# A change to a kernel

A Trainium2 kernel in raw Bass for eight cores. Each change is traced through the code before it is run; then its result is given, and at the end why.

## The inputs

From the reference program:

~~~python
D_MODEL = 1024
BATCH = 1
SEQ = 512
DEPTH = 1
BRANCH_WIDTH = D_MODEL // 2
A_DK = 64
A_DV = 2 * A_DK
A_HEADS = BRANCH_WIDTH // A_DV
A_QK = A_HEADS * 2 * A_DK
B_DK = 64
B_DV = 64
B_HEADS = BRANCH_WIDTH // B_DV
B_GROUPS = 2
B_HPG = B_HEADS // B_GROUPS
CMP_LEN = 32
CMP_STRIDE = 16
SLC_LEN = 64
SLC_TOPK = 16
WIN = 512
PHI_HIDDEN = 256
N_NSA_BRANCH = 3
C_WIDTH = BRANCH_WIDTH
C_WINDOWS = (2, 4, 8, 16)
C_GROUPS = len(C_WINDOWS)
C_GDIM = C_WIDTH // C_GROUPS
N_BRANCH = 3
Q_BLOCK = 128
EPS = 1e-6
NEG_INF = -1e30
BIG = 1e30
SPLIT_SIZES = (A_QK, A_QK, BRANCH_WIDTH, BRANCH_WIDTH,
               B_HEADS * B_DK, N_NSA_BRANCH * 2 * B_GROUPS * B_DK,
               B_HEADS * N_NSA_BRANCH, BRANCH_WIDTH,
               C_WIDTH, C_WIDTH,
               N_BRANCH * D_MODEL)
N_IN = sum(SPLIT_SIZES)
kernel_name = 'hybrid_diff_nsa_pool_block'
_drawn_inputs = setup_inputs
def setup_inputs(seed: int = 0) -> dict:
    key = jax.random.key(seed)
    ks = jax.random.split(key, 20)
    L, D = DEPTH, D_MODEL
    nrm = lambda k, shape, s: jax.random.normal(k, shape, jnp.float32) * s
    return {
        'x': nrm(ks[0], (BATCH, SEQ, D), 1.0),
        'norm_g': 1.0 + nrm(ks[1], (L, D), 0.1),
        'w_in': nrm(ks[2], (L, D, N_IN), D ** -0.5),
        'a_q_g': 1.0 + nrm(ks[3], (L, A_DK), 0.1),
        'a_k_g': 1.0 + nrm(ks[4], (L, A_DK), 0.1),
        'a_lam': nrm(ks[5], (L, 4, A_DK), 0.1),
        'a_subln_g': 1.0 + nrm(ks[6], (L, A_DV), 0.1),
        'b_q_g': 1.0 + nrm(ks[7], (L, B_DK), 0.1),
        'b_k_g': 1.0 + nrm(ks[8], (L, N_NSA_BRANCH, B_DK), 0.1),
        'b_cmp_pos': nrm(ks[9], (L, 2, CMP_LEN, B_DK), 0.1),
        'b_phi_w1': nrm(ks[10], (L, 2, CMP_LEN * B_DK, PHI_HIDDEN), (CMP_LEN * B_DK) ** -0.5),
        'b_phi_w2': nrm(ks[11], (L, 2, PHI_HIDDEN, B_DK), PHI_HIDDEN ** -0.5),
        'c_w': nrm(ks[12], (L, C_GROUPS, C_GDIM, C_GDIM), C_GDIM ** -0.5),
        'c_scale': 1.0 + nrm(ks[13], (L, C_WIDTH), 0.1),
        'w_branch': nrm(ks[14], (L, N_BRANCH, BRANCH_WIDTH, D), BRANCH_WIDTH ** -0.5),
        'w_out': nrm(ks[15], (L, D, D), D ** -0.5),
    }
def setup_inputs(seed=0):
    import zlib
    import numpy as np
    out = dict(_drawn_inputs(seed))
    spreads = {}
    factors = {'a_lam': 17.954, 'b_q_g': 8.0, 'b_k_g': 8.0, 'b_cmp_pos': 6.185, 'a_k_g': 2.889}
    for name, (base, spread) in spreads.items():
        noise = np.random.default_rng([zlib.crc32(name.encode()), seed]).standard_normal(out[name].shape)
        drawn = base * np.exp(spread * noise) if base else spread * noise
        out[name] = __import__('jax').numpy.asarray(drawn.astype(out[name].dtype))
    for name, factor in factors.items():
        out[name] = (out[name] * factor).astype(out[name].dtype)
    return out
~~~

## The kernel

This version passes the check below. Parts that the changes do not touch are left out, as marked.

~~~python
import math
from contextlib import ExitStack
import numpy as np
import concourse.bass as bass
from concourse import mybir
F32, F32R, BF16 = mybir.dt.float32, mybir.dt.float32r, mybir.dt.bfloat16
ALU, ACT, AX = mybir.AluOpType, mybir.ActivationFunctionType, mybir.AxisListType
P = 128
NCORES = 8
EPS, NEG = 1e-6, -1e30
G, HALO = 2, 16
CMP_STRIDE = 16
LAM_INIT = 0.8 - 0.6 * math.exp(-0.3 * 0)
WINDOWS = (2, 4, 8, 16)
STREAM = """sw.0 sw.1 bq.0 bq.1 ag.0 ag.1 aq.0 aq.1 cmp.0 bg.0 bg.1 cg.0 ak.0 cg.1 mg0.0 mg0.1 mg0.2 ak.1 mg0.3 ph.0 ph.1 ph.2 ph.3
    mg1.0 av.0 mg1.1 mg1.2 mg1.3 cu.0 av.1 cu.1 mg2.0 mg2.1 mg2.2 mg2.3 wb2.0 wb2.1 wb1.0 wb1.1 wb0.0 wb0.1 wo.0 wo.1 wo.2 wo.3""".split()
ITEM = 2048
SCHEDULE = """
    x 0, split sw 0, x 1, split sw 1, x 2, split sw 2, x 3, split sw 3, kv sw 0, x 4, x 5, split sw 4, kv sw 1, x 6, x 7, split sw 5,
    kv sw 2, ownh, ssq 0, ssum 0, split sw 6, kv sw 3, ssq 1, ssum 1, split sw 7, kv sw 4, consts, kv sw 5, own bq.0, sums,
    kv sw 6, osum, own bq.1, qs bq, kv sw 7, rdiag, kd sw 0, ks sw 0, own ag.0, qn bq, kd sw 1, ks sw 1, kn sw 0, bbg, kd sw 2, ks sw 2, kn sw 1,
    qtr bq, kd sw 3, ks sw 3, drain bbg, qtd bq, gates, own ag.1, kn sw 2, drain ag, split cmp 0, kn sw 3, own aq.0, gate ag, ktr sw 0, ktd sw 0,
    own aq.1, split cmp 1, qs aq, cmp 0, ktr sw 1, ktd sw 1, qn aq, split cmp 2, cmp 1, rrow, own bg.0, split cmp 3,
    sc 4, mx 4, cmp 2, split ak 0, ps 4, own bg.1, drain bg, qtr aq, qtd aq, cmp 3, split ak 1, pt 4, ptd 4, sc 5, mx 5, own cg.0,
    cmpd 0, cmpd 1, gate bg, split ak 2, ps 5, own cg.1, kv ak 0, drain cg, split ak 3, pt 5, ptd 5, sc 6, mx 6, xb 0, xb 1, gate cg, kv ak 1, ps 6,
    own mg0.0, pt 6, ptd 6, sc 7, mx 7, split ak 4, gtr bg, kv ak 2, ps 7, own mg0.1, own mg0.2, pt 7, ptd 7, split ak 5, sc 8, mx 8,
    kv ak 3, ps 8, own mg0.3, drain mg0, pv 0, drain pv0, split ak 6, own ph.0, pt 8, ptd 8, sc 9, mx 9, kv ak 4, ps 9, split ak 7,
    own ph.1, pt 9, ptd 9, sc 10, mx 10, kv ak 5, ps 10, own ph.2, pt 10, ptd 10, sc 11, mx 11, late, own ph.3, drain ph, split av 0, kv ak 6,
    ps 11, own mg1.0, htr, pt 11, ptd 11, split av 1, kv ak 7, phi2, kd ak 0, ks ak 0, own mg1.1, kd ak 1, ks ak 1,
    kd ak 2, kn ak 0, ks ak 2, pv 1, drain pv1, kd ak 3, kn ak 1, ks ak 3, split av 2, own mg1.2, kctr, kv av 0, kn ak 2, ktr ak 0, ktd ak 0,
    split av 3, kn ak 3, csc, kv av 1, cps, ktr ak 1, ktd ak 1, own mg1.3, drain mg1, split av 4, kv av 2, cpt, ktr ak 2, ktd ak 2,
    own cu.0, pv 2, drain pv2, split av 5, kv av 3, ktr ak 3, ktd ak 3, own cu.1, drain cu, split av 6, kv av 4, sc 0, mx 0, gtr cg, ps 0, pool,
    drain pool, split av 7, kv av 5, pt 0, ptd 0, sc 1, mx 1, cw, drain cw, ps 1, own mg2.0, kv av 6, pt 1, ptd 1, sc 2, mx 2, ps 2,
    own mg2.1, kv av 7, pt 2, ptd 2, sc 3, mx 3, ps 3, kd av 0, kd av 1, own mg2.2, kd av 2, kd av 3, own mg2.3, drain mg2, pt 3, ptd 3,
    own wb2.0, pva, own wb2.1, oas, merge 2, oan, own wb1.0, own wb1.1, otr, otd, merge 1,
    own wb0.0, merge0 0, own wb0.1, mtr 0, merge0 1, own wo.0, mtr 1, own wo.1, own wo.2, final 0, own wo.3, final 1
"""
NCONST = 8 + 1 + 32 + 4
def hybrid_trunk(nc, xc, wst, misc_in, late_in, xr_in, out):
    D, SEQ = xc.shape[1] // 512 * 128, 512
    NT, NK, Q, DK = SEQ // P, D // P, out.shape[0], 64
    QH = Q + HALO
    BW = D // 2
    AH = BW // (2 * DK)
    BH = BW // DK
    HPG = BH // G
    CP = SEQ // CMP_STRIDE
    NCMP = CP - 1
    CMP_LEN = 2 * CMP_STRIDE
    LP = CMP_LEN // 2
    HID, NH = 256, 2
    NG = 3 * HPG
    HB = BW // 2
    NSLOT, NUNIT = 7, 4
    UNIT = 512
    NROWS = 12 * DK
    def parse(text):
        return tuple(int(w) if w.isdigit() else w for w in text.split())
    steps = [parse(t) for t in SCHEDULE.split(",")]
    steps = [s if len(s) > 1 else s + (0,) for s in steps]
    def chunk_of(name):
        return name.split(".")[0]
    KV = ("sw", "cmp", "ak", "av")
    OWN = [n for n in STREAM if chunk_of(n) not in KV]
    assert OWN == [s[1] for s in steps if s[0] == "own"]
    SPLITS = [s[1:] for s in steps if s[0] == "split"]
    kv_steps = [s[1:] if s[0] == "kv" else ("cmp", s[1]) for s in steps if s[0] in ("kv", "cmp")]
    assert SPLITS == kv_steps
    kv_tiles = [(c, t) for c in KV for t in range(2 if c == "cmp" else NT)]
    LAST = {"sw": 7, "cmp": 3, "ak": 7, "av": 7}
    k_tiles = [("sw", t) for t in range(NT)] + [("ak", t) for t in range(NT)]
    chunks = []
    for s in steps:
        c = {"own": lambda: chunk_of(s[1]), "pv": lambda: f"pv{s[1]}"}.get(s[0], lambda: s[0])()
        if s[0] in ("own", "bbg", "pv", "pva", "pool", "cw") and c not in chunks:
            chunks.append(c)
    SMALL = [c for c in chunks if c in ("bbg", "pva", "pool", "cw") or c[:2] == "pv"]
    TANHS = [s[1] for s in steps if s[0] == "drain" and s[1] in ("ag", "bg", "cg", "ph")]
    MGS = [s[1] for s in steps if s[0] == "drain" and s[1][:2] == "mg"]
    def drains_dve():
        for s in steps:
            if s[0] == "qn":
                yield s[1]
            elif s[0] == "drain" and s[1] in ("ph", "cw", "pv0", "pv1", "pv2"):
                yield s[1]
            elif s[0] == "oan":
                yield "pva"
            elif s[0] == "merge":
                yield f"wb{s[1]}"
            elif s[0] == "merge0" and s[1] == 1:
                yield "wb0"
    DVE_DRAINED = list(drains_dve())
    sq_jobs = [("k",) + s[1:] if s[0] == "ks" else s for s in steps if s[0] in ("ks", "qs", "oas")]
    assert [j[1:] for j in sq_jobs if j[0] == "k"] == [s[1:] for s in steps if s[0] == "kd" and s[1] != "av"]
    assert [s[1:] for s in steps if s[0] == "kn"] == k_tiles
    TR_KINDS = ("osum", "sums", "rrow", "ktr", "qtr", "pt", "gtr", "otr", "htr", "phi2", "kctr", "cpt", "mtr")
    tr_jobs = [s for s in steps if s[0] in TR_KINDS]
# ... lines 98 to 101 left out
    units = [("A", h, h, h) for h in range(AH)] + [("S", a, AH + a, 0) for a in range(HPG)] + \
# ... lines 103 to 105 left out
    with ctx:
        def sem(name):
            return ctx.enter_context(nc.semaphore(name))
        def sb(name, shape, dt, c=ctx):
            return c.enter_context(nc.sbuf_tensor(name, shape, dt))
        ring = sb("ring", [P, NSLOT, ITEM], F32)
        kv_hi, kv_lo = sb("kv_hi", [P, NUNIT, UNIT], F32R), sb("kv_lo", [P, NUNIT, UNIT], F32R)
        early = ExitStack()
        KB_hi, KB_lo = sb("KB_hi", [P, 2, SEQ], F32R, early), sb("KB_lo", [P, 2, SEQ], F32R, early)
        early.close()
        early = ExitStack()
        late = sb("late_sb", [P, 4 * P + 4 * Q], F32, early)
        pT, oC, oBg = (sb(n, [P, 4, Q], F32, early) for n in ("pT", "oC", "oBg"))
        acc = sb("acc", [P, BW], F32, early)
        early.close()
        sb("all_of_KB", [P, 4 * SEQ], F32)
        early = ExitStack()
        kn = sb("kn", [P, NT * BW], F32, early)
        early.close()
        vA, vB = sb("vA", [P, NT, BW], F32), sb("vB", [P, NT, 2, P], F32)
        Q_hi, Q_lo = sb("Q_hi", [P, AH + HPG, P], F32R), sb("Q_lo", [P, AH + HPG, P], F32R)
        ho = sb("ho", [P, NK, QH], F32)
        Pr = sb("Pr", [P, 2, SEQ], F32)
        sqk = sb("sqk", [P, 2, BW], F32)
        rall = sb("rall", [P, SEQ], F32)
        S = [sb(f"S_{b}", [P, BW], F32) for b in range(3)]
        U = sb("U", [QH, BW], F32)
# ... lines 133 to 145 left out
        early = ExitStack()
        xall = sb("xall", [P, NK, SEQ], F32, early)
        early.close()
        T2 = sb("T2", [P, 2, G, SEQ], F32)
        X = sb("X", [P, LP, 2, G * CP], F32)
        early = ExitStack()
        WT = sb("WT", [P, AH, NT, Q], F32, early)
        early.close()
        PT = sb("PT", [P, NT, HPG, P], F32)
        early = ExitStack()
        misc = sb("misc_sb", [P, misc_in.shape[1]], F32, early)
# ... lines 157 to 161 left out
        early = ExitStack()
        xr, y_, mT = sb("xr_sb", [P, BW], F32, early), sb("y_", [P, BW], F32, early), sb("mT", [P, NK, Q], F32, early)
        oA = sb("oA", [P, 4, Q], F32, early)
        early.close()
        hT_hi, hT_lo = sb("hT_hi", [P, NK, SEQ], F32R), sb("hT_lo", [P, NK, SEQ], F32R)
        PS = ctx.enter_context(nc.psum_tensor("PS", [P, 8, 512], F32))
        B_OWN, B_SC, B_TR = 4, 6, 7
# ... lines 169 to 188 left out
        gcol, qp, pos, cs = cin[:, 0:NK], cin[:, NK:NK + 1], cin[:, NK + 1:NK + 1 + 2 * LP], cin[:, NK + 1 + 2 * LP:]
        cw, band = late[:, 0:4 * P], late[:, 4 * P:4 * P + 4 * Q]
        def col(a, n=1):
            return st[:, a:a + n]
        rt, ro, r80, mt, mo, m80, e2, e2o, hro = col(0, 4), col(4), col(5), col(6, 4), col(10), col(11), col(12, 4), col(16), col(17)
# ... lines 194 to 197 left out
        PARTS = [(0, 1), (1, 2), (2, 4), (4, 6), (6, 8)]
        def part(k):
            return [i for i, (a, b) in enumerate(PARTS) if a <= k < b][0]
# ... lines 201 to 204 left out
        misc_done, late_done, xr_done, stored = sem("misc_done"), sem("late_done"), sem("xr_done"), sem("stored")
        pool_consts, pool_first, dve_consts = sem("pool_consts"), sem("pool_first"), sem("dve_consts")
        hT_hi_done, hT_lo_done, hi_done, lo_done, used_kv = (sem(n) for n in ("hT_hi_done", "hT_lo_done", "hi_done", "lo_done", "used_kv"))
        ho_done, sqo_done, sso_done, mo_done, ro_done = (sem(n) for n in ("ho_done", "sqo_done", "sso_done", "mo_done", "ro_done"))
        sqx_done, ssum_done, mt_done, rt_done, diag_done, rrow_done = (sem(n) for n in (
            "sqx_done", "ssum_done", "mt_done", "rt_done", "diag_done", "rrow_done"))
        kv_made, k_copied, kn_done, va_done, t2_half, t2_done = (sem(n) for n in ("kv_made", "k_copied", "kn_done", "va_done", "t2_half", "t2_done"))
        sq_done, ss_done, rk_done = sem("sq_done"), sem("ss_done"), sem("rk_done")
        tr_made, tr_hi, tr_free = sem("tr_made"), sem("tr_hi"), sem("tr_free")
        used_own, small_made, dve_drained = sem("used_own"), sem("small_made"), sem("dve_drained")
# ... lines 215 to 222 left out
        def linker(eng, s):
            n = [0]
            def link(ins):
                n[0] += 1
                ins.then_inc(s, 1)
                eng.wait_ge(s, n[0])
            return link
        def slot_of(name):
            return STREAM.index(name) % NSLOT
        def wait_loaded(eng, name):
            n = STREAM.index(name)
            eng.wait_ge(ring_in[n % NSLOT], 16 * (n // NSLOT + (0 if n % NSLOT < 2 else 1)))
        def wait_own(eng, name):
            eng.wait_ge(used_own, OWN.index(name) + 1)
        def last_item(c):
            return [n for n in OWN if chunk_of(n) == c][-1]
        def wait_made(eng, c):
            if c in SMALL:
                eng.wait_ge(small_made, SMALL.index(c) + 1)
            else:
                wait_own(eng, last_item(c))
        TAIL_BANK = {"wb2": 2, "wb1": 3, "wb0": 0, "wo": 1}
        ALTERNATING = [c for c in chunks if c not in TAIL_BANK]
        def own_bank(c):
            if c in TAIL_BANK:
                return PS[:, TAIL_BANK[c], :]
            return PS[:, B_OWN + ALTERNATING.index(c) % 2, :]
        def wait_own_bank(eng, c):
            if c in TAIL_BANK:
                eng.wait_ge(va_done, NT)
            elif ALTERNATING.index(c) >= 2:
                wait_drained(eng, ALTERNATING[ALTERNATING.index(c) - 2])
        def half_bank(c, h):
            return (own_bank(c) if h == 0 else PS[:, B_OWN + (0 if c == "wb0" else 1), :])[:, 0:HB]
        def wait_drained(eng, c):
            if c in ("ag", "bg", "cg"):
                eng.wait_ge(th_made, TANHS.index(c) + 1)
            elif c in MGS:
                eng.wait_ge(mg_done, MGS.index(c) + 1)
            elif c == "cu":
                eng.wait_ge(u_done, 1)
            elif c == "bbg":
                eng.wait_ge(g3_tanh, 1)
            elif c == "pool":
                eng.wait_ge(pT_done, 1)
            else:
                eng.wait_ge(dve_drained, DVE_DRAINED.index(c) + 1)
        def raw_of(c, k):
            per = 4
            name = f"{c}.{k // per}"
            return name, ring[:, slot_of(name), (k % per) * UNIT:(k % per + 1) * UNIT]
        def unit(c, k):
            return SPLITS.index((c, k))
        def wait_unit_used(eng, u):
            c, k = SPLITS[u]
            if k == LAST[c]:
                eng.wait_ge(kv_made, kv_tiles.index((c, 1 if c == "cmp" else NT - 1)) + 1)
            else:
                eng.wait_ge(used_kv, len([1 for c_, k_ in SPLITS[:u + 1] if k_ != LAST[c_]]))
        def wait_kv_made(eng, c, t):
            eng.wait_ge(kv_made, kv_tiles.index((c, t)) + 1)
        def wait_kn(eng, c, t):
            eng.wait_ge(kn_done, k_tiles.index((c, t)) + 1)
        def wait_copied(eng, c, t):
            eng.wait_ge(k_copied, k_tiles.index((c, t)) + 1)
        def kn_of(c, t):
            n = BW if c == "ak" else HB
            return kn[:, t * n:(t + 1) * n]
        KV_ALL = len(kv_tiles)
        def wait_bank_free(eng, c, t):
            if c == "cmp" or (c == "ak" and t >= 2):
                wait_copied(eng, "sw", t)
            elif c == "ak":
                eng.wait_ge(t2_half, t + 1)
            elif c == "av":
                wait_copied(eng, "ak", t)
        tr_bank = PS[:, B_TR, :]
        def wait_tr_made(eng, job):
            eng.wait_ge(tr_made, tr_jobs.index(job) + 1)
        def wait_tr_free(eng, job):
            if tr_jobs.index(job):
                eng.wait_ge(tr_free, tr_jobs.index(job))
        def wait_tr_drained(eng, job):
            eng.wait_ge(tr_free, tr_jobs.index(job) + 1)
        def free_tr(ins):
            ins.then_inc(tr_free, 1)
        def wait_hi(eng, job):
            eng.wait_ge(tr_hi, hi_jobs.index(job) + 1)
        def halves(v):
            return v[:, 0:4 * Q].rearrange("p (j m q) -> p m j q", j=2, m=2)
        def four(v):
            return v.rearrange("p (m j) q -> p m j q", m=2)
        def bc(v, shape):
            while len(v.shape) < len(shape):
                v = v.unsqueeze(len(v.shape))
            return v.broadcast_to(shape)
        def blocks_of(eng, c):
            for g in range(G):
                b = T2[:, c, g, :]
                src = bass.AP(b.tensor, b.offset, [list(b.ap[0]), [2, LP], [CMP_STRIDE, NCMP]])
                ins = eng.tensor_tensor(X[:, :, c, g * CP:g * CP + NCMP], src,
                                        bc(pos[:, c * LP:(c + 1) * LP], [P, LP, NCMP]), ALU.add)
            return ins
        def store(eng, n, h):
            eng.dma_start(out[:, n * BW + h * HB:n * BW + (h + 1) * HB], acc[n * Q:(n + 1) * Q, h * HB:(h + 1) * HB]).then_inc(stored, 16)
        block = ctx.enter_context(nc.Block())
        @block.sync
        def _(sp):
            def x_part(i):
                a, b = PARTS[i]
                sp.dma_start(xall[:, a:b, :].rearrange("p k t -> p (k t)"), xc[:, NCONST + a * SEQ:NCONST + b * SEQ]).then_inc(x_in[i], 16)
            def sw_part(i):
                a, b = PARTS[i]
                r = slice((a % 4) * UNIT, (a % 4 + b - a) * UNIT)
                sp.dma_start(ring[:, a // 4, r], wst[a // 4, :, r]).then_inc(sw_in[i], 16)
# ... lines 338 to 341 left out
            for n, name in enumerate(STREAM):
                if n < 2:
                    continue
                if n >= NSLOT:
                    was = STREAM[n - NSLOT]
                    c = chunk_of(was)
                    if c in KV:
                        sp.wait_ge(lo_done, unit(c, 4 * int(was.split(".")[1]) + 3) + 1)
                    else:
                        wait_own(sp, was)
                sp.dma_start(ring[:, n % NSLOT, :], wst[n]).then_inc(ring_in[n % NSLOT], 16)
            for h in range(2):
                sp.wait_ge(out_done, h + 1)
                store(sp, 0, h)
            sp.wait_ge(stored, 16 * 4)
        @block.gpsimd
        def _(pool):
# ... lines 359 to 373 left out
            def power(dst, src, scale, add):
                link(pool.tensor_scalar(dst, src, scale, add, ALU.mult, ALU.add))
                return pool.tensor_tensor(dst, dst, half_pow[0:dst.shape[0], :].broadcast_to(list(dst.shape)), ALU.pow)
# ... lines 377 to 432 left out
        def _(act):
# ... lines 434 to 437 left out
            for step in steps:
# ... lines 439 to 468 left out
                elif kind == "kd":
                    t = step[2]
                    wait_kv_made(act, a, t)
                    bank = PS[:, t, :]
                    act.wait_ge(rt_done, 1)
                    if a == "av":
                        wait_tr_made(act, ("ktr", "ak", NT - 1))
                        if t == NT - 1:
                            act.dma_start(xr[:, :], xr_in).then_inc(xr_done, 16)
                        act.activation(vA[:, t, :], bank, ACT.Copy, scale=rt[:, t:t + 1]).then_inc(va_done, 1)
                        continue
                    j = sq_jobs.index(("k",) + step[1:])
                    parts = bank.rearrange("p (b v n) -> p b v n", b=2, v=2)
                    k_ = kn_of(a, t)
# ... lines 483 to 485 left out
                    else:
                        wait_tr_made(act, ("ktr", "sw", 1))
                        ins = act.activation(k_, bank, ACT.Copy)
                    ins.then_inc(k_copied, 1)
                    wait_copied(act, a, t)
                    if j >= 2:
                        act.wait_ge(ss_done, j - 1)
                    act.activation(sqk[:, j % 2, 0:k_.shape[1]], k_, ACT.Square).then_inc(sq_done, 1)
                elif kind == "qs":
                    wait_made(act, a)
                    j = sq_jobs.index(step)
                    if j >= 2:
                        act.wait_ge(ss_done, j - 1)
                    act.activation(sqk[:, j % 2, 0:HB], own_bank(a)[:, 0:HB], ACT.Square).then_inc(sq_done, 1)
                elif kind == "oas":
                    wait_made(act, "pva")
                    j = sq_jobs.index(step)
                    if j >= 2:
                        act.wait_ge(ss_done, j - 1)
                    act.activation(sqk[:, j % 2, 0:HB], own_bank("pva")[:, 0:HB], ACT.Square).then_inc(sq_done, 1)
                elif kind == "ktd":
                    job = ("ktr",) + step[1:]
                    wait_tr_made(act, job)
                    t = step[2]
                    if a == "ak":
                        act.activation(KA_hi[:, :, t * P:(t + 1) * P], tr_bank.rearrange("p (b s) -> p b s", b=AH), ACT.Copy).then_inc(tr_hi, 1)
                    else:
                        act.activation(KB_hi[:, :, 2 * t * P:2 * (t + 1) * P].rearrange("p b (t s) -> p t b s", t=2),
# ... lines 514 to 564 left out
                elif kind == "ptd":
                    job = ("pt", a)
                    wait_tr_made(act, job)
                    if units[a][0] == "A":
                        if a == 0:
                            wait_made(act, "pv1")
                        free_tr(act.activation(WT[:, a, :, :], tr_bank[:, 0:NT * Q].rearrange("p (k q) -> p k q", k=NT), ACT.Copy))
                    else:
                        if units[a][0] == "W":
                            wait_made(act, "pv0")
                        free_tr(act.activation(PT[:, :, units[a][1], :], tr_bank.rearrange("p (k q) -> p k q", k=NT), ACT.Copy))
# ... lines 576 to 625 left out
        def _(dve):
            link = linker(dve, dve_link)
            def low(dst, src, hi):
                return dve.tensor_tensor(dst, src, hi.bitcast(F32), ALU.subtract)
            for step in steps:
# ... lines 631 to 731 left out
                    src = halves(tr_bank)
                    low(four(Q_lo[0:Q, u0:u0 + 4, 0:Q]), src[0:Q], four(Q_hi[0:Q, u0:u0 + 4, 0:Q]))
                    free_tr(low(four(Q_lo[Q:2 * Q, u0:u0 + 4, Q:2 * Q]), src[Q:2 * Q], four(Q_hi[Q:2 * Q, u0:u0 + 4, Q:2 * Q])))
                elif kind == "gates":
                    v = G3[:, :, :].rearrange("p a j -> p (a j)")
                    dve.wait_ge(g3_tanh, 1)
                    link(dve.tensor_scalar(v, v, 1.0, 0.5, ALU.add, ALU.mult))
# ... lines 739 to 787 left out
                elif kind == "oan":
                    j = sq_jobs.index(("oas", 0))
                    dve.wait_ge(rk_done, j + 1)
                    t = y_[:, 0:HB]
                    dve.wait_ge(kv_made, KV_ALL)
                    link(dve.tensor_tensor(t.rearrange("p (h d) -> p h d", h=2), own_bank("pva")[:, 0:HB].rearrange("p (h d) -> p h d", h=2),
                                           bc(rk[:, j % 4, 0:2], [P, 2, 2 * DK]), ALU.mult))
                    dve.sem_inc(dve_drained, 1)
                    link(dve.tensor_tensor(zag[:, :], zag[:, :], t, ALU.mult))
# ... lines 797 to 846 left out
                    link(dve.scalar_tensor_tensor(y_[:, h], S[0][:, h], 1.0, half_bank("wb0", a), ALU.add, ALU.mult))
# ... lines 848 to 856 left out
                    dve.tensor_tensor(acc[:, h], half_bank("wo", a), xr[:, h], ALU.add).then_inc(out_done, 1)
        @block.tensor
        def _(pe):
            pe.wait_ge(pool_consts, 1)
            def rows_(n):
                return slice(n * Q, (n + 1) * Q)
            def own_piece(name):
# ... lines 864 to 892 left out
                    for k in range(4 * i, 4 * i + 4):
                        o = (k % 4) * BW
                        ins = pe.matmul(bank[0:QH, :], ho[:, k, :], w[:, o:o + BW], start=k == 0, stop=k == NK - 1)
                elif c in ("wb1", "wb2"):
                    for k in range(2 * i, 2 * i + 2):
                        for n in range(2):
                            o = (k % 2) * D + n * BW
# ... lines 900 to 932 left out
            def small_bank(c):
                wait_own_bank(pe, c)
                return own_bank(c)
            def three(o, s, m, start, stop):
                pe.matmul(o, s[0], m[0], start=start, stop=False)
                pe.matmul(o, s[0], m[1], start=False, stop=False)
                return pe.matmul(o, s[1], m[0], start=False, stop=stop)
            def transposes(step, views):
                wait_tr_free(pe, step)
                for i, v in enumerate(views):
                    n = v.shape[0]
                    ins = pe.transpose(tr_bank[0:v.shape[1], i * n:(i + 1) * n], v, ident[0:n, 0:n])
                ins.then_inc(tr_made, 1)
            def blocks(z, n):
                return [z[:, i * P:(i + 1) * P] for i in range(n)]
            for step in steps:
# ... lines 949 to 1050 left out
                elif kind == "pv":
# ... lines 1052 to 1058 left out
                    else:
                        wait_tr_drained(pe, ("cpt", 0))
                        for g in range(G):
                            ins = pe.matmul(bank[rows_(g), 0:HB].rearrange("p (a q) -> p a q", a=HPG), Vrep[:, rows_(g)],
                                            PTc[:, :, rows_(g)], start=True, stop=True)
                    ins.then_inc(small_made, 1)
                elif kind == "pva":
                    bank = small_bank("pva")
                    wait_tr_drained(pe, ("pt", AH - 1))
                    pe.wait_ge(va_done, NT)
                    for j in range(2):
                        for t in range(NT):
                            for m in range(2):
                                h = 2 * m + j
                                ins = pe.matmul(bank[rows_(m), j * P:(j + 1) * P], WT[:, h, t, :], vA[:, t, h * P:(h + 1) * P],
                                                start=t == 0, stop=t == NT - 1)
                    ins.then_inc(small_made, 1)
                elif kind == "pool":
                    bank = small_bank("pool")
                    pe.wait_ge(u_done, 1)
# ... lines 1079 to 1111 left out
def by_k(w, per):
    k, n = w.shape[0] // P, w.shape[1]
    return w.reshape(k // per, per, P, n).transpose(0, 2, 1, 3).reshape(k // per, P, per * n)
def kernel(x, norm_g, w_in, a_q_g, a_k_g, a_lam, a_subln_g, b_q_g, b_k_g, b_cmp_pos, b_phi_w1, b_phi_w2, c_w, c_scale,
           w_branch, w_out):
    from concourse.bass_utils import run_bass_kernel_spmd
    S, D = x.shape[1:]
    q, bw, dk = S // NCORES, D // 2, 64
# ... lines 1120 to 1124 left out
    def pairs(v):
        return v.reshape(-1, G, bw // (dk * G), dk).transpose(0, 2, 1, 3).reshape(-1, bw)
    widths["bq"], widths["bg"] = pairs(widths["bq"]), pairs(widths["bg"])
    bank = {n: by_k(widths[n], 8 if n == "cmp" else 4) for n in ("aq", "ak", "av", "ag", "bq", "cmp", "sw", "bg", "cu", "cg")}
# ... lines 1129 to 1133 left out
    wst = np.stack([bank[n.split(".")[0]][int(n.split(".")[1])] for n in STREAM])
    def columns(v):
        return v.reshape(D // P, P, -1).transpose(1, 0, 2).reshape(P, -1)
    xT = x[0].T
    padded = np.concatenate([np.zeros((D, HALO), x.dtype), xT], axis=1)
    rows = np.concatenate([v.reshape(-1) for v in (a_q_g, a_k_g, b_q_g, b_k_g, a_subln_g, a_lam)])
    w2 = b_phi_w2[0].reshape(2, 2, P, dk).transpose(2, 0, 1, 3).reshape(P, -1)
    wst = np.ascontiguousarray(wst)
    maps = []
    for c in range(NCORES):
        t = np.arange(c * q, (c + 1) * q)
        band = np.zeros((P, 4, q), np.float32)
# ... lines 1146 to 1149 left out
        maps.append({"xc": np.concatenate([norm_g[0].reshape(D // P, P).T, np.tile(t, 2)[:, None],
# ... lines 1151 to 1153 left out
                     "misc": np.concatenate([columns(padded[:, c * q:c * q + q + HALO]), columns(widths["bbg"]),
                                             np.broadcast_to(rows, (P, rows.size)), w2], axis=1),
                     "late": np.concatenate([c_w[0].transpose(1, 0, 2).reshape(P, -1), band.reshape(P, -1)], axis=1),
                     "xr": np.ascontiguousarray(x[0, c * q:(c + 1) * q].reshape(q, 2, bw).transpose(1, 0, 2).reshape(P, bw))})
    nc = bass.Bass("TRN2", target_bir_lowering=False)
    names = ["xc", "wst", "misc", "late", "xr"]
    args = [nc.dram_tensor(n, list(maps[0][n].shape), F32, kind="ExternalInput").ap() for n in names]
    args.append(nc.dram_tensor("out", [q, D], F32, kind="ExternalOutput").ap())
    hybrid_trunk(nc, *args)
# ... lines 1163 to 1165 left out
~~~

## The check

Each version is built for the chip and then run in the instruction-level simulator with its race detector on. The run must end, and the outputs must be finite and agree with the reference within bounds. A version can fail by a data race, a semaphore race, a deadlock, NaN or inf, wrong values, a read of memory that it has not written, or a refusal by the build. The simulator fills memory that was never written with NaN and refuses most reads of bytes that still belong to an earlier tile. The race detector takes semaphore waits and drains, with what follows from them, as order. Queue order serves between TensorE's matmuls and transposes, except in the row-tile case below; on another engine it does not order a compute instruction's write after an earlier compute instruction's read, whatever the distance. It also counts as data races, when nothing orders them, two engines on one PSUM bank and 32-partition quadrant, reads included; two matmuls from different row tiles of one tiling mode into one bank and quadrant; and two Pool instructions in which different Q7 cores both read or both write the same 16 partitions, the cores being counted from each operand's start partition. A wait on an engine's compute instruction covers its earlier compute instructions. Most reads of SBUF or PSUM bytes last written under another tensor's name are refused, padding included.

## Change 1, to the kernel above

~~~diff
--- before.py
+++ after.py
@@ -13,11 +13,11 @@
 LAM_INIT = 0.8 - 0.6 * math.exp(-0.3 * 0)
 WINDOWS = (2, 4, 8, 16)
 STREAM = """sw.0 sw.1 bq.0 bq.1 ag.0 ag.1 aq.0 aq.1 cmp.0 bg.0 bg.1 cg.0 ak.0 cg.1 mg0.0 mg0.1 mg0.2 ak.1 mg0.3 ph.0 ph.1 ph.2 ph.3
-    mg1.0 av.0 mg1.1 mg1.2 mg1.3 cu.0 av.1 cu.1 mg2.0 mg2.1 mg2.2 mg2.3 wb2.0 wb2.1 wb1.0 wb1.1 wb0.0 wb0.1 wo.0 wo.1 wo.2 wo.3""".split()
+    mg1.0 mg1.1 mg1.2 mg1.3 cu.0 cu.1 mg2.0 mg2.1 mg2.2 mg2.3 wb2.0 wb2.1 av.0 av.1 wb1.0 wb1.1 wb0.0 wb0.1 wo.0 wo.1 wo.2 wo.3""".split()
 ITEM = 2048
 SCHEDULE = """
     x 0, split sw 0, x 1, split sw 1, x 2, split sw 2, x 3, split sw 3, kv sw 0, x 4, x 5, split sw 4, kv sw 1, x 6, x 7, split sw 5,
-    kv sw 2, ownh, ssq 0, ssum 0, split sw 6, kv sw 3, ssq 1, ssum 1, split sw 7, kv sw 4, consts, kv sw 5, own bq.0, sums,
+    kv sw 2, ssq 0, ssum 0, split sw 6, kv sw 3, ssq 1, ssum 1, split sw 7, kv sw 4, ownh, kv sw 5, consts, own bq.0, sums,
     kv sw 6, osum, own bq.1, qs bq, kv sw 7, rdiag, kd sw 0, ks sw 0, own ag.0, qn bq, kd sw 1, ks sw 1, kn sw 0, bbg, kd sw 2, ks sw 2, kn sw 1,
     qtr bq, kd sw 3, ks sw 3, drain bbg, qtd bq, gates, own ag.1, kn sw 2, drain ag, split cmp 0, kn sw 3, own aq.0, gate ag, ktr sw 0, ktd sw 0,
     own aq.1, split cmp 1, qs aq, cmp 0, ktr sw 1, ktd sw 1, qn aq, split cmp 2, cmp 1, rrow, own bg.0, split cmp 3,
@@ -25,18 +25,19 @@
     cmpd 0, cmpd 1, gate bg, split ak 2, ps 5, own cg.1, kv ak 0, drain cg, split ak 3, pt 5, ptd 5, sc 6, mx 6, xb 0, xb 1, gate cg, kv ak 1, ps 6,
     own mg0.0, pt 6, ptd 6, sc 7, mx 7, split ak 4, gtr bg, kv ak 2, ps 7, own mg0.1, own mg0.2, pt 7, ptd 7, split ak 5, sc 8, mx 8,
     kv ak 3, ps 8, own mg0.3, drain mg0, pv 0, drain pv0, split ak 6, own ph.0, pt 8, ptd 8, sc 9, mx 9, kv ak 4, ps 9, split ak 7,
-    own ph.1, pt 9, ptd 9, sc 10, mx 10, kv ak 5, ps 10, own ph.2, pt 10, ptd 10, sc 11, mx 11, late, own ph.3, drain ph, split av 0, kv ak 6,
-    ps 11, own mg1.0, htr, pt 11, ptd 11, split av 1, kv ak 7, phi2, kd ak 0, ks ak 0, own mg1.1, kd ak 1, ks ak 1,
-    kd ak 2, kn ak 0, ks ak 2, pv 1, drain pv1, kd ak 3, kn ak 1, ks ak 3, split av 2, own mg1.2, kctr, kv av 0, kn ak 2, ktr ak 0, ktd ak 0,
-    split av 3, kn ak 3, csc, kv av 1, cps, ktr ak 1, ktd ak 1, own mg1.3, drain mg1, split av 4, kv av 2, cpt, ktr ak 2, ktd ak 2,
-    own cu.0, pv 2, drain pv2, split av 5, kv av 3, ktr ak 3, ktd ak 3, own cu.1, drain cu, split av 6, kv av 4, sc 0, mx 0, gtr cg, ps 0, pool,
-    drain pool, split av 7, kv av 5, pt 0, ptd 0, sc 1, mx 1, cw, drain cw, ps 1, own mg2.0, kv av 6, pt 1, ptd 1, sc 2, mx 2, ps 2,
-    own mg2.1, kv av 7, pt 2, ptd 2, sc 3, mx 3, ps 3, kd av 0, kd av 1, own mg2.2, kd av 2, kd av 3, own mg2.3, drain mg2, pt 3, ptd 3,
-    own wb2.0, pva, own wb2.1, oas, merge 2, oan, own wb1.0, own wb1.1, otr, otd, merge 1,
+    own ph.1, pt 9, ptd 9, sc 10, mx 10, kv ak 5, ps 10, own ph.2, pt 10, ptd 10, sc 11, mx 11, late, own ph.3, drain ph, kv ak 6,
+    ps 11, own mg1.0, htr, pt 11, ptd 11, kv ak 7, phi2, kd ak 0, ks ak 0, own mg1.1, kd ak 1, ks ak 1,
+    kd ak 2, kn ak 0, ks ak 2, pv 1, drain pv1, kd ak 3, kn ak 1, ks ak 3, own mg1.2, xn, kctr, kn ak 2, ktr ak 0, ktd ak 0,
+    kn ak 3, own mg1.3, drain mg1, csc, ktr ak 1, ktd ak 1, own cu.0, cps, ktr ak 2, ktd ak 2, own cu.1, drain cu, cpt,
+    pv 2, drain pv2, ktr ak 3, ktd ak 3, gtr cg, pool, drain pool, sc 0, mx 0, ps 0, cw, drain cw, own mg2.0, pt 0, ptd 0, sc 1, mx 1, ps 1,
+    own mg2.1, pt 1, ptd 1, sc 2, mx 2, ps 2,
+    own mg2.2, pt 2, ptd 2, sc 3, mx 3, ps 3, own mg2.3, drain mg2, own wb2.0, pt 3, ptd 3, own wb2.1, merge 2,
+    wx 0, wxd 0, wx 1, wxd 1, wx 2, wxd 2, wx 3, wxd 3, wx 4, wxd 4, wx 5, wxd 5, wx 6, wxd 6, wx 7, wxd 7,
+    own av.0, own av.1, oas, oan, own wb1.0, own wb1.1, otr, otd, merge 1,
     own wb0.0, merge0 0, own wb0.1, mtr 0, merge0 1, own wo.0, mtr 1, own wo.1, own wo.2, final 0, own wo.3, final 1
 """
 NCONST = 8 + 1 + 32 + 4
-def hybrid_trunk(nc, xc, wst, misc_in, late_in, xr_in, out):
+def hybrid_trunk(nc, xc, wst, misc_in, late_in, xr_in, xn_in, out):
     D, SEQ = xc.shape[1] // 512 * 128, 512
     NT, NK, Q, DK = SEQ // P, D // P, out.shape[0], 64
     QH = Q + HALO
@@ -60,21 +61,21 @@
     steps = [s if len(s) > 1 else s + (0,) for s in steps]
     def chunk_of(name):
         return name.split(".")[0]
-    KV = ("sw", "cmp", "ak", "av")
+    KV = ("sw", "cmp", "ak")
     OWN = [n for n in STREAM if chunk_of(n) not in KV]
     assert OWN == [s[1] for s in steps if s[0] == "own"]
     SPLITS = [s[1:] for s in steps if s[0] == "split"]
     kv_steps = [s[1:] if s[0] == "kv" else ("cmp", s[1]) for s in steps if s[0] in ("kv", "cmp")]
     assert SPLITS == kv_steps
     kv_tiles = [(c, t) for c in KV for t in range(2 if c == "cmp" else NT)]
-    LAST = {"sw": 7, "cmp": 3, "ak": 7, "av": 7}
+    LAST = {"sw": 7, "cmp": 3, "ak": 7}
     k_tiles = [("sw", t) for t in range(NT)] + [("ak", t) for t in range(NT)]
     chunks = []
     for s in steps:
         c = {"own": lambda: chunk_of(s[1]), "pv": lambda: f"pv{s[1]}"}.get(s[0], lambda: s[0])()
-        if s[0] in ("own", "bbg", "pv", "pva", "pool", "cw") and c not in chunks:
+        if s[0] in ("own", "bbg", "pv", "pool", "cw") and c not in chunks:
             chunks.append(c)
-    SMALL = [c for c in chunks if c in ("bbg", "pva", "pool", "cw") or c[:2] == "pv"]
+    SMALL = [c for c in chunks if c in ("bbg", "pool", "cw") or c[:2] == "pv"]
     TANHS = [s[1] for s in steps if s[0] == "drain" and s[1] in ("ag", "bg", "cg", "ph")]
     MGS = [s[1] for s in steps if s[0] == "drain" and s[1][:2] == "mg"]
     def drains_dve():
@@ -84,14 +85,14 @@
             elif s[0] == "drain" and s[1] in ("ph", "cw", "pv0", "pv1", "pv2"):
                 yield s[1]
             elif s[0] == "oan":
-                yield "pva"
+                yield "av"
             elif s[0] == "merge":
                 yield f"wb{s[1]}"
             elif s[0] == "merge0" and s[1] == 1:
                 yield "wb0"
     DVE_DRAINED = list(drains_dve())
     sq_jobs = [("k",) + s[1:] if s[0] == "ks" else s for s in steps if s[0] in ("ks", "qs", "oas")]
-    assert [j[1:] for j in sq_jobs if j[0] == "k"] == [s[1:] for s in steps if s[0] == "kd" and s[1] != "av"]
+    assert [j[1:] for j in sq_jobs if j[0] == "k"] == [s[1:] for s in steps if s[0] == "kd"]
     assert [s[1:] for s in steps if s[0] == "kn"] == k_tiles
     TR_KINDS = ("osum", "sums", "rrow", "ktr", "qtr", "pt", "gtr", "otr", "htr", "phi2", "kctr", "cpt", "mtr")
     tr_jobs = [s for s in steps if s[0] in TR_KINDS]
@@ -119,10 +120,8 @@
         acc = sb("acc", [P, BW], F32, early)
         early.close()
         sb("all_of_KB", [P, 4 * SEQ], F32)
-        early = ExitStack()
-        kn = sb("kn", [P, NT * BW], F32, early)
-        early.close()
-        vA, vB = sb("vA", [P, NT, BW], F32), sb("vB", [P, NT, 2, P], F32)
+        kn = sb("kn", [P, NT * BW], F32)
+        vB = sb("vB", [P, NT, 2, P], F32)
         Q_hi, Q_lo = sb("Q_hi", [P, AH + HPG, P], F32R), sb("Q_lo", [P, AH + HPG, P], F32R)
         ho = sb("ho", [P, NK, QH], F32)
         Pr = sb("Pr", [P, 2, SEQ], F32)
@@ -149,7 +148,7 @@
         T2 = sb("T2", [P, 2, G, SEQ], F32)
         X = sb("X", [P, LP, 2, G * CP], F32)
         early = ExitStack()
-        WT = sb("WT", [P, AH, NT, Q], F32, early)
+        WT = sb("WT", [P, NT, AH, Q], F32, early)
         early.close()
         PT = sb("PT", [P, NT, HPG, P], F32)
         early = ExitStack()
@@ -162,6 +161,7 @@
         early = ExitStack()
         xr, y_, mT = sb("xr_sb", [P, BW], F32, early), sb("y_", [P, BW], F32, early), sb("mT", [P, NK, Q], F32, early)
         oA = sb("oA", [P, 4, Q], F32, early)
+        xn, PHT = sb("xn_sb", [P, NT, D], F32, early), sb("PHT", [P, NK, AH, Q], F32, early)
         early.close()
         hT_hi, hT_lo = sb("hT_hi", [P, NK, SEQ], F32R), sb("hT_lo", [P, NK, SEQ], F32R)
         PS = ctx.enter_context(nc.psum_tensor("PS", [P, 8, 512], F32))
@@ -208,7 +208,8 @@
         ho_done, sqo_done, sso_done, mo_done, ro_done = (sem(n) for n in ("ho_done", "sqo_done", "sso_done", "mo_done", "ro_done"))
         sqx_done, ssum_done, mt_done, rt_done, diag_done, rrow_done = (sem(n) for n in (
             "sqx_done", "ssum_done", "mt_done", "rt_done", "diag_done", "rrow_done"))
-        kv_made, k_copied, kn_done, va_done, t2_half, t2_done = (sem(n) for n in ("kv_made", "k_copied", "kn_done", "va_done", "t2_half", "t2_done"))
+        kv_made, k_copied, kn_done, t2_half, t2_done = (sem(n) for n in ("kv_made", "k_copied", "kn_done", "t2_half", "t2_done"))
+        xn_done, wx_made, wx_drained = sem("xn_done"), sem("wx_made"), sem("wx_drained")
         sq_done, ss_done, rk_done = sem("sq_done"), sem("ss_done"), sem("rk_done")
         tr_made, tr_hi, tr_free = sem("tr_made"), sem("tr_hi"), sem("tr_free")
         used_own, small_made, dve_drained = sem("used_own"), sem("small_made"), sem("dve_drained")
@@ -241,7 +242,7 @@
                 eng.wait_ge(small_made, SMALL.index(c) + 1)
             else:
                 wait_own(eng, last_item(c))
-        TAIL_BANK = {"wb2": 2, "wb1": 3, "wb0": 0, "wo": 1}
+        TAIL_BANK = {"wb1": 3, "wb0": 0, "wo": 1}
         ALTERNATING = [c for c in chunks if c not in TAIL_BANK]
         def own_bank(c):
             if c in TAIL_BANK:
@@ -249,7 +250,7 @@
             return PS[:, B_OWN + ALTERNATING.index(c) % 2, :]
         def wait_own_bank(eng, c):
             if c in TAIL_BANK:
-                eng.wait_ge(va_done, NT)
+                eng.wait_ge(wx_drained, NK)
             elif ALTERNATING.index(c) >= 2:
                 wait_drained(eng, ALTERNATING[ALTERNATING.index(c) - 2])
         def half_bank(c, h):
@@ -294,8 +295,10 @@
                 wait_copied(eng, "sw", t)
             elif c == "ak":
                 eng.wait_ge(t2_half, t + 1)
-            elif c == "av":
-                wait_copied(eng, "ak", t)
+        WX_ORDER = [s[1] for s in steps if s[0] == "wx"]
+        assert WX_ORDER == [s[1] for s in steps if s[0] == "wxd"] == [0, 1, 2, 3, 4, 5, 6, 7]
+        def wx_bank(k):
+            return PS[:, k % 4, (k // 4) * AH * Q:(k // 4 + 1) * AH * Q]
         tr_bank = PS[:, B_TR, :]
         def wait_tr_made(eng, job):
             eng.wait_ge(tr_made, tr_jobs.index(job) + 1)
@@ -347,6 +350,8 @@
                     c = chunk_of(was)
                     if c in KV:
                         sp.wait_ge(lo_done, unit(c, 4 * int(was.split(".")[1]) + 3) + 1)
+                    elif c == "av":
+                        wait_own(sp, "av.1")
                     else:
                         wait_own(sp, was)
                 sp.dma_start(ring[:, n % NSLOT, :], wst[n]).then_inc(ring_in[n % NSLOT], 16)
@@ -471,12 +476,6 @@
                     wait_kv_made(act, a, t)
                     bank = PS[:, t, :]
                     act.wait_ge(rt_done, 1)
-                    if a == "av":
-                        wait_tr_made(act, ("ktr", "ak", NT - 1))
-                        if t == NT - 1:
-                            act.dma_start(xr[:, :], xr_in).then_inc(xr_done, 16)
-                        act.activation(vA[:, t, :], bank, ACT.Copy, scale=rt[:, t:t + 1]).then_inc(va_done, 1)
-                        continue
                     j = sq_jobs.index(("k",) + step[1:])
                     parts = bank.rearrange("p (b v n) -> p b v n", b=2, v=2)
                     k_ = kn_of(a, t)
@@ -491,6 +490,14 @@
                     if j >= 2:
                         act.wait_ge(ss_done, j - 1)
                     act.activation(sqk[:, j % 2, 0:k_.shape[1]], k_, ACT.Square).then_inc(sq_done, 1)
+                elif kind == "xn":
+                    act.wait_ge(kv_made, KV_ALL)
+                    for h in range(2):
+                        act.dma_start(xn[:, 2 * h:2 * h + 2, :].rearrange("p t d -> p (t d)"), xn_in[h]).then_inc(xn_done, 16)
+                    act.dma_start(xr[:, :], xr_in).then_inc(xr_done, 16)
+                elif kind == "wxd":
+                    act.wait_ge(wx_made, a + 1)
+                    act.activation(PHT[:, a, :, :].rearrange("p h q -> p (h q)"), wx_bank(a), ACT.Copy, scale=gcol[:, a:a + 1]).then_inc(wx_drained, 1)
                 elif kind == "qs":
                     wait_made(act, a)
                     j = sq_jobs.index(step)
@@ -498,11 +505,11 @@
                         act.wait_ge(ss_done, j - 1)
                     act.activation(sqk[:, j % 2, 0:HB], own_bank(a)[:, 0:HB], ACT.Square).then_inc(sq_done, 1)
                 elif kind == "oas":
-                    wait_made(act, "pva")
+                    wait_made(act, "av")
                     j = sq_jobs.index(step)
                     if j >= 2:
                         act.wait_ge(ss_done, j - 1)
-                    act.activation(sqk[:, j % 2, 0:HB], own_bank("pva")[:, 0:HB], ACT.Square).then_inc(sq_done, 1)
+                    act.activation(sqk[:, j % 2, 0:HB], own_bank("av")[:, 0:HB], ACT.Square).then_inc(sq_done, 1)
                 elif kind == "ktd":
                     job = ("ktr",) + step[1:]
                     wait_tr_made(act, job)
@@ -565,11 +572,7 @@
                 elif kind == "ptd":
                     job = ("pt", a)
                     wait_tr_made(act, job)
-                    if units[a][0] == "A":
-                        if a == 0:
-                            wait_made(act, "pv1")
-                        free_tr(act.activation(WT[:, a, :, :], tr_bank[:, 0:NT * Q].rearrange("p (k q) -> p k q", k=NT), ACT.Copy))
-                    else:
+                    if units[a][0] != "A":
                         if units[a][0] == "W":
                             wait_made(act, "pv0")
                         free_tr(act.activation(PT[:, :, units[a][1], :], tr_bank.rearrange("p (k q) -> p k q", k=NT), ACT.Copy))
@@ -732,6 +735,11 @@
                     src = halves(tr_bank)
                     low(four(Q_lo[0:Q, u0:u0 + 4, 0:Q]), src[0:Q], four(Q_hi[0:Q, u0:u0 + 4, 0:Q]))
                     free_tr(low(four(Q_lo[Q:2 * Q, u0:u0 + 4, Q:2 * Q]), src[Q:2 * Q], four(Q_hi[Q:2 * Q, u0:u0 + 4, Q:2 * Q])))
+                elif kind == "ptd" and units[a][0] == "A":
+                    wait_tr_made(dve, ("pt", a))
+                    if a == 0:
+                        wait_made(dve, "pv1")
+                    free_tr(dve.tensor_tensor(WT[:, :, a, :], tr_bank[:, 0:NT * Q].rearrange("p (k q) -> p k q", k=NT), bc(rt, [P, NT, Q]), ALU.mult))
                 elif kind == "gates":
                     v = G3[:, :, :].rearrange("p a j -> p (a j)")
                     dve.wait_ge(g3_tanh, 1)
@@ -790,7 +798,7 @@
                     dve.wait_ge(rk_done, j + 1)
                     t = y_[:, 0:HB]
                     dve.wait_ge(kv_made, KV_ALL)
-                    link(dve.tensor_tensor(t.rearrange("p (h d) -> p h d", h=2), own_bank("pva")[:, 0:HB].rearrange("p (h d) -> p h d", h=2),
+                    link(dve.tensor_tensor(t.rearrange("p (h d) -> p h d", h=2), own_bank("av")[:, 0:HB].rearrange("p (h d) -> p h d", h=2),
                                            bc(rk[:, j % 4, 0:2], [P, 2, 2 * DK]), ALU.mult))
                     dve.sem_inc(dve_drained, 1)
                     link(dve.tensor_tensor(zag[:, :], zag[:, :], t, ALU.mult))
@@ -893,6 +901,15 @@
                     for k in range(4 * i, 4 * i + 4):
                         o = (k % 4) * BW
                         ins = pe.matmul(bank[0:QH, :], ho[:, k, :], w[:, o:o + BW], start=k == 0, stop=k == NK - 1)
+                elif c == "av":
+                    wait_loaded(pe, "av.1")
+                    pe.wait_ge(wx_drained, NK)
+                    for k in range(NK):
+                        wk = ring[:, slot_of(f"av.{k // 4}"), :]
+                        for m in range(2):
+                            h = 2 * m + i
+                            o = (k % 4) * BW + h * P
+                            ins = pe.matmul(bank[rows_(m), i * P:(i + 1) * P], PHT[:, k, h, :], wk[:, o:o + P], start=k == 0, stop=k == NK - 1)
                 elif c in ("wb1", "wb2"):
                     for k in range(2 * i, 2 * i + 2):
                         for n in range(2):
@@ -1062,17 +1079,18 @@
                             ins = pe.matmul(bank[rows_(g), 0:HB].rearrange("p (a q) -> p a q", a=HPG), Vrep[:, rows_(g)],
                                             PTc[:, :, rows_(g)], start=True, stop=True)
                     ins.then_inc(small_made, 1)
-                elif kind == "pva":
-                    bank = small_bank("pva")
-                    wait_tr_drained(pe, ("pt", AH - 1))
-                    pe.wait_ge(va_done, NT)
-                    for j in range(2):
-                        for t in range(NT):
-                            for m in range(2):
-                                h = 2 * m + j
-                                ins = pe.matmul(bank[rows_(m), j * P:(j + 1) * P], WT[:, h, t, :], vA[:, t, h * P:(h + 1) * P],
-                                                start=t == 0, stop=t == NT - 1)
-                    ins.then_inc(small_made, 1)
+                elif kind == "wx":
+                    if a == 0:
+                        pe.wait_ge(xn_done, 32)
+                        wait_tr_drained(pe, ("pt", AH - 1))
+                    if a < 4:
+                        wait_copied(pe, "ak", a)
+                    else:
+                        pe.wait_ge(wx_drained, a - 3)
+                    for t in range(NT):
+                        ins = pe.matmul(wx_bank(a), xn[:, t, a * P:(a + 1) * P], WT[:, t, :, :].rearrange("p h q -> p (h q)"),
+                                        start=t == 0, stop=t == NT - 1)
+                    ins.then_inc(wx_made, 1)
                 elif kind == "pool":
                     bank = small_bank("pool")
                     pe.wait_ge(u_done, 1)
@@ -1139,6 +1157,7 @@
     rows = np.concatenate([v.reshape(-1) for v in (a_q_g, a_k_g, b_q_g, b_k_g, a_subln_g, a_lam)])
     w2 = b_phi_w2[0].reshape(2, 2, P, dk).transpose(2, 0, 1, 3).reshape(P, -1)
     wst = np.ascontiguousarray(wst)
+    xn = np.ascontiguousarray(x[0].reshape(2, 2, P, D).transpose(0, 2, 1, 3).reshape(2, P, 2 * D))
     maps = []
     for c in range(NCORES):
         t = np.arange(c * q, (c + 1) * q)
@@ -1154,9 +1173,10 @@
                      "misc": np.concatenate([columns(padded[:, c * q:c * q + q + HALO]), columns(widths["bbg"]),
                                              np.broadcast_to(rows, (P, rows.size)), w2], axis=1),
                      "late": np.concatenate([c_w[0].transpose(1, 0, 2).reshape(P, -1), band.reshape(P, -1)], axis=1),
-                     "xr": np.ascontiguousarray(x[0, c * q:(c + 1) * q].reshape(q, 2, bw).transpose(1, 0, 2).reshape(P, bw))})
+                     "xr": np.ascontiguousarray(x[0, c * q:(c + 1) * q].reshape(q, 2, bw).transpose(1, 0, 2).reshape(P, bw)),
+                     "xn": xn})
     nc = bass.Bass("TRN2", target_bir_lowering=False)
-    names = ["xc", "wst", "misc", "late", "xr"]
+    names = ["xc", "wst", "misc", "late", "xr", "xn"]
     args = [nc.dram_tensor(n, list(maps[0][n].shape), F32, kind="ExternalInput").ap() for n in names]
     args.append(nc.dram_tensor("out", [q, D], F32, kind="ExternalOutput").ap())
     hybrid_trunk(nc, *args)
~~~

### Trace

**1. Hunks.**
- STREAM moves `av.0`/`av.1` behind `wb2.1`. SCHEDULE drops split/kv/kd `av` and `pva`, adds `xn`, `wx`, `wxd`, `own av.*`, and moves `ownh`, `consts`, `csc`, `cps`, `cpt`, `sc 0`.
- KV and LAST lose `av`; the SMALL and DVE_DRAINED names change.
- SBUF: `kn` is plain, `vA` goes, `WT` becomes [P,NT,AH,Q], `xn` and `PHT` join the overlay in front of `hT_hi`/`hT_lo`.
- Semaphores: `va_done` goes; `xn_done`, `wx_made`, `wx_drained` come.
- TAIL_BANK loses `wb2`; the tail wait uses `wx_drained`; `wx_bank` uses banks 0-3.
- SP: the slot of `av.0` waits for `av.1`.
- ACT: `kd av` goes; `xn` DMAs and `wxd` come. `ptd` of A units moves to DVE with a factor `rt`.
- PE: `own av` and `wx` replace `pva`. Host: `xn`.

**2. Builder assertions.** OWN from the new STREAM runs ... mg1.0-3, cu.0-1, mg2.0-3, wb2.0-1, av.0-1, wb1, wb0, wo; the `own` steps run the same way. SPLITS is sw 0-7, cmp 0-3, ak 0-7, equal to the kv/cmp list. The `kd` list equals the `ks` list, and `kn` covers sw 0-3, ak 0-3. WX_ORDER holds. KV_ALL is 4+2+4 = 10.

**3. Space.** `vA` (4·512·4 = 8 KiB) sat on `kn` (8 KiB), so a permanent `kn` costs nothing extra. The overlay holds xr 2, y_ 2, mT 2, oA 1, xn 16, PHT 8 KiB: 31744 bytes. The two hT tensors take 32768 bytes, so the overlay ends 1024 bytes inside them. `WT` stays at 4 KiB on `PT`'s 8 KiB.

**4. Does the xn DMA hit live hT bytes?** ACT runs `act.wait_ge(kv_made, KV_ALL)` before the three DMAs. Value 10 comes with tile ak 3 in `kv ak 7`, the last PE projection reading hT. The splits write the weight units, not hT, and the hT producers precede those matmuls. `xr` moves earlier behind the same wait. `PHT` is written by ACT later in the same stream. Closed by that wait.

**5. xn content.** Host: `reshape(2,2,P,D).transpose(0,2,1,3)` puts token (2h+t)·128+p in partition p. The DMA halves fill xn[:,0:2] and xn[:,2:4]; each adds 16 and PE waits for 32, the full total. No partial count is used.

**6. WT on DVE.** `tr_bank[:, 0:256]` as [P,4,64] times `bc(rt, [P,4,64])`: one PSUM input, one SBUF input, both legal. Output `WT[:, :, a, :]`; a = 0..3 fills all 16 blocks. Who orders `rt`? ACT waits `rt_done` before the k copies; those feed kn, ktr and the A scores behind `pt 0`, and DVE waits for tr_made of `pt 0`. WT overlays PT, whose last reader is `pv 1`: `wait_made(dve, "pv1")` precedes a = 0, and DVE's tr_made waits cover a = 1..3.
ACT lost the drain but keeps `wait_tr_made(act, job)`, so its knowledge that `pt a` has read Pr remains. tr_free still rises once per job, and each new job waits for the preceding count; a mixed set of draining engines stays ordered.

**7. wx banks.** wx 0: bank 0 columns 0:256, lhsT xn[:,t,0:128], rhs [128,256], t = 0..3, start at t = 0. It waits `wait_copied("ak", 0)`, ACT's read of that bank. wx 3 uses bank 3 with copy 3. wx 4 uses bank 0 columns 256:512 and waits wx_drained 1, so wxd 0 has finished reading. wx 7 waits 4. Does the start at wx 4 harm group 0? The flag clears bits over the bank and not data, as the Trainium skill states on the PSUM page; group 0 is complete and drained. Each wxd waits wx_made a+1, and the following PE work goes to another bank. No collision appears.
PE reads WT after `wait_tr_drained(("pt", 3))`, a DVE increment covering all four WT writes.

**8. Algebra.** Old: sum over t of W·rt·(x·g)·Wv. New: `WT` carries rt per token, wx sums tokens for each channel, `wxd` scales by gcol[:,a] for channel a·128+p, and av sums channels. PHT[:,k,h,:] matches WT's (h q) order. `o = (k % 4)*BW + h*P` matches `by_k(..., 4)` and head width 128. For i=0: h=0 to rows 0:64, h=2 to rows 64:128, columns 0:128; i=1: heads 1 and 3, columns 128:256. This is the old pva placement.
Two groups interleave over k in different quadrants, and i=1's start meets finished groups. K is 128 throughout, so only column tiles differ.

**9. Ring.** av.0 is index 35, slot 0; av.1 is 36, slot 1. wait_loaded for av.1 asks 16·5, and slot 1 receives indices 8,15,22,29,36: five loads. Index 35 replaces cu.1 and 36 replaces mg2.0, both consumed before. Both pieces read both slots, so could index 42 (wo.1) overwrite slot 0 too soon? `wait_own(sp, "av.1")` closes it; 43 waits for av.1 itself. wb1 to wo.0 (37-41) replace mg2.1..wb2.1, so nothing waits forward. The generic wait for av.0 is in a left-out line of `own_piece`.

**10. Alternating banks.** The list is bq, ag, bbg, aq, bg, cg, mg0, pv0, ph, mg1, pv1, cu, pv2, pool, cw, mg2, wb2, av (0-17). wb2 takes bank 4 and waits for cw; av takes bank 5 and waits for mg2. `merge 2` precedes `oan`, so dve_drained's order follows DVE_DRAINED.
wb0's second half writes bank 4 and wo's bank 5. Does PE know DVE has read them? `otr` transposes the result of oan and precedes wb0; its wait covers oan and the earlier merge 2. The wait itself is left out, but the data dependence requires it. wb1 (bank 3) and the first halves (banks 0, 1) wait wx_drained 8.

**11. Reordering.** tr_jobs places cpt after ktr ak 2, but tr_made and tr_free indices come from the same list. ktd ak 0 and 1 already touched interleaved KA columns before cps, so KA cannot share cps's live bytes by that evidence. Waits printed for the new steps point backward in SCHEDULE. The bodies of ownh, consts and cps are left out; their moves cannot be checked fully.

**12. Forecast.** No fault follows from the printed lines. The riskiest new access is the 16 KiB xn load over hT, closed by `act.wait_ge(kv_made, KV_ALL)`; next is the slot of av.0, closed by `wait_own(sp, "av.1")`. Residual risk lies in the unseen bodies of moved steps and the unseen lifetime of cin. The version is expected to pass.

Verdict before the run: it passes the check (chance of passing: 79 in 100).

### Result

The version passed the check. It also gave the right result on a Trainium2 chip.

## Why change 1 passed

A near version deadlocked:

~~~text
DeadlockException: Deadlock detected!
simulate(): machine quiescent with 5 timeline(s) still parked — deadlock:
  Core 0: PE waits for ACT, ACT waits for PE.
  Core 0: PE is stuck at I-1770 (EventSemaphore, just before kernel.py:1105): mg_done (Sem160) is 2 and must be >= 3. ACT I-569 (Activation, kernel.py:548) would add 1, but comes 9 instructions after I-560, where ACT is stuck.
  Core 0: ACT is stuck at I-560 (EventSemaphore, just before kernel.py:565): tr_made (Sem152) is 26 and must be >= 27. PE I-1786 (Matmult, kernel.py:1061) would add 1, but comes 16 instructions after I-1770, where PE is stuck; 5 more instructions would add to it.
[cut]
~~~

From that version to this one:

~~~diff
--- before.py
+++ after.py
@@ -30,6 +30,6 @@
     kd ak 2, kn ak 0, ks ak 2, pv 1, drain pv1, kd ak 3, kn ak 1, ks ak 3, own mg1.2, xn, kctr, kn ak 2, ktr ak 0, ktd ak 0,
     kn ak 3, own mg1.3, drain mg1, csc, ktr ak 1, ktd ak 1, own cu.0, cps, ktr ak 2, ktd ak 2, own cu.1, drain cu, cpt,
-    ktr ak 3, ktd ak 3, pv 2, drain pv2, own mg2.0, sc 0, mx 0, gtr cg, ps 0, pool,
-    drain pool, pt 0, ptd 0, sc 1, mx 1, cw, drain cw, ps 1, own mg2.1, pt 1, ptd 1, sc 2, mx 2, ps 2,
+    pv 2, drain pv2, ktr ak 3, ktd ak 3, gtr cg, pool, drain pool, sc 0, mx 0, ps 0, cw, drain cw, own mg2.0, pt 0, ptd 0, sc 1, mx 1, ps 1,
+    own mg2.1, pt 1, ptd 1, sc 2, mx 2, ps 2,
     own mg2.2, pt 2, ptd 2, sc 3, mx 3, ps 3, own mg2.3, drain mg2, own wb2.0, pt 3, ptd 3, own wb2.1, merge 2,
     wx 0, wxd 0, wx 1, wxd 1, wx 2, wxd 2, wx 3, wxd 3, wx 4, wxd 4, wx 5, wxd 5, wx 6, wxd 6, wx 7, wxd 7,
~~~

The narrowest place is the alternation of two PSUM banks. `wait_own_bank` makes each chunk outside `TAIL_BANK` wait for the drain of the chunk two places earlier, and `chunks` takes its order from first appearance in SCHEDULE.

In the near version `own mg2.0` came before `pool` and `cw`. That gives pv2 12, mg2 13, pool 14, cw 15, so `cw` waits for `drain mg2`. As mg2 is third in MGS, the wait is `mg_done` >= 3. That is the message's PE wait at I-1770, and ACT I-569 would supply the count.

ACT reaches that drain only after `ptd 1`, whose `wait_tr_made(act, job)` needs `pt 1`. Counting TR_KINDS, `pt 0` is job 26 and `pt 1` job 27, which fits ACT's wait. The 5 further increments are pt 2, pt 3, otr and the two mtr. On PE, `pt 1` stands behind `cw`, so the cycle closes. It would close without `ptd 1` too: `own mg2.1` to `own mg2.3` also stand behind `cw` on PE, and mg2 cannot be drained before they are made.

Here the schedule reads `pool, drain pool, sc 0, mx 0, ps 0, cw, drain cw, own mg2.0`. The indices are pool 13, cw 14, mg2 15, wb2 16, av 17. Now cw waits for pv2, mg2 for pool, wb2 for cw and av for mg2, and each drain is scheduled before its waiter. The deciding rule comes from the code; the message confirms the cycle.

The trace in hindsight. The forecast was right. Step 10 decided it: its list, recounted as bq 0 to av 17, puts cw before mg2. It names the waits of wb2 and av, but not those of cw (pv2) and mg2 (pool). The wait of cw is where the near version failed.

One sentence is false, in step 11, and the forecast does not turn on it.

Step 11 says that `ktd ak 0` and `ktd ak 1` already came before `cps`; the kernel before the change ran only `ktd ak 0` ahead of `cps`, so the evidence for `ktd ak 1` and `ktd ak 2` is missing and the KA argument is a guess. Step 6's last reader of PT and its account of Pr, step 9's generic wait for av.0, and step 10's `otr` wait rest on left-out lines. The clean run settles these for this schedule, as it does the moved `ownh`, `consts` and `cps`, and the lifetime of `cin`. The chip result was right too.

To carry over. When a schedule edit moves a chunk whose PSUM bank alternates by order of first appearance, recompute the indices, name the drain each chunk then waits for, and check that the draining engine can reach it without needing later work from the waiting engine.
